# A change to a kernel

A Trainium2 kernel in raw Bass. Each change is traced through the code before it is run; then its result is given, and at the end why.

## The inputs

From the reference program:

~~~python
D_MODEL = 2048
BATCH = 1
SEQ = 256
DEPTH = 1
CTX_LEN = 256
GRID_W = 64
N_BRANCH = 4
BRANCH_W = D_MODEL // N_BRANCH
GROUP_W = 128
N_GROUPS = BRANCH_W // GROUP_W
N_IN_SLICES = 8
IN_W = N_IN_SLICES * BRANCH_W
POOL_WINDOWS = (2, 4, 8, 16)
CHUNK = 128
CONV_W = 4
LRU_C = 8.0
NA_HEADS = N_GROUPS
NA_HEAD_DIM = GROUP_W
NA_WIN_R = 8
NA_WIN_C = 16
D_FF = -(-(8 * D_MODEL) // (3 * 256)) * 256
EPS = 1e-6
NEG_INF = -1e30
kernel_name = "hybrid_pool_sgu_rglru_natten_gated_merge"
_drawn_inputs = setup_inputs
def setup_inputs(seed: int = 0) -> dict:
    key = jax.random.key(seed)
    ks = jax.random.split(key, 32)
    f32 = jnp.float32
    D = D_MODEL
    def nrm(k, shape, std):
        return jax.random.normal(k, shape, f32) * std
    a_c = jax.random.uniform(ks[21], (DEPTH, 2, BRANCH_W), f32, 0.9, 0.999)
    a_base = a_c ** (1.0 / LRU_C)
    return {
        "x": nrm(ks[0], (BATCH, SEQ, D), 1.0),
        "c": nrm(ks[1], (BATCH, D), 1.0),
        "ctx": nrm(ks[2], (BATCH, CTX_LEN, D), 1.0),
        "c_ctx": nrm(ks[3], (D,), 1.0),
        "w_mod": nrm(ks[4], (DEPTH, D, 6 * D), 0.5 * D ** -0.5),
        "b_mod": nrm(ks[5], (DEPTH, 6 * D), 0.02),
        "g_mix": 1.0 + nrm(ks[6], (DEPTH, D), 0.02),
        "g_ffn": 1.0 + nrm(ks[7], (DEPTH, D), 0.02),
        "g_final": 1.0 + nrm(ks[8], (D,), 0.02),
        "w_in": nrm(ks[9], (DEPTH, D, IN_W), D ** -0.5),
        "w_pool": nrm(ks[10], (DEPTH, N_GROUPS, GROUP_W, GROUP_W), GROUP_W ** -0.5),
        "pool_scale": 1.0 + nrm(ks[11], (DEPTH, BRANCH_W), 0.1),
        "gmlp_ln_g": 1.0 + nrm(ks[12], (DEPTH, BRANCH_W), 0.02),
        "w_sp": nrm(ks[13], (DEPTH, N_GROUPS, CHUNK, CHUNK), CHUNK ** -0.5),
        "b_sp": 1.0 + nrm(ks[14], (DEPTH, N_GROUPS, CHUNK), 0.1),
        "conv_w": nrm(ks[15], (DEPTH, CONV_W, BRANCH_W), CONV_W ** -0.5),
        "conv_b": nrm(ks[16], (DEPTH, BRANCH_W), 0.02),
        "w_rg": nrm(ks[17], (DEPTH, 2, N_GROUPS, GROUP_W, GROUP_W), GROUP_W ** -0.5),
        "b_rg": nrm(ks[18], (DEPTH, 2, BRANCH_W), 0.1),
        "w_ig": nrm(ks[19], (DEPTH, 2, N_GROUPS, GROUP_W, GROUP_W), GROUP_W ** -0.5),
        "b_ig": nrm(ks[20], (DEPTH, 2, BRANCH_W), 0.1),
        "lru_lam": jnp.log(a_base) - jnp.log1p(-a_base),
        "rpb": nrm(ks[22], (DEPTH, NA_HEADS, 2 * NA_WIN_R - 1, 2 * NA_WIN_C - 1), 0.1),
        "w_branch": nrm(ks[23], (DEPTH, N_BRANCH, BRANCH_W, D), BRANCH_W ** -0.5),
        "w_gate": nrm(ks[24], (DEPTH, D, N_BRANCH, D), D ** -0.5),
        "w_out": nrm(ks[25], (DEPTH, D, D), D ** -0.5),
        "w_ffn_gate": nrm(ks[26], (DEPTH, D, D_FF), D ** -0.5),
        "w_ffn_up": nrm(ks[27], (DEPTH, D, D_FF), D ** -0.5),
        "w_ffn_down": nrm(ks[28], (DEPTH, D_FF, D), D_FF ** -0.5),
    }
def setup_inputs(seed=0):
    import zlib
    import numpy as np
    out = dict(_drawn_inputs(seed))
    spreads = {}
    factors = {'g_mix': 5.79,
     'g_ffn': 33.597,
     'g_final': 23.021,
     'pool_scale': 14.576,
     'gmlp_ln_g': 67.16,
     'b_sp': 14.015,
     'b_rg': 23.971,
     'b_ig': 20.673,
     'rpb': 200.0,
     'conv_b': 10.387}
    for name, (base, spread) in spreads.items():
        noise = np.random.default_rng([zlib.crc32(name.encode()), seed]).standard_normal(out[name].shape)
        drawn = base * np.exp(spread * noise) if base else spread * noise
        out[name] = __import__('jax').numpy.asarray(drawn.astype(out[name].dtype))
    for name, factor in factors.items():
        out[name] = (out[name] * factor).astype(out[name].dtype)
    return out
~~~

## The kernel

This version passes the check below. Parts that the changes do not touch are left out, as marked.

~~~python
from contextlib import ExitStack
import numpy as np
import concourse.bass as bass
from concourse import mybir
F32 = mybir.dt.float32
F32R = mybir.dt.float32r
ALU = mybir.AluOpType
ACT = mybir.ActivationFunctionType
AX_X = mybir.AxisListType.X
P = 128
D = 2048
T = 256
KT = D // P
BW = 512
# ... lines 15 to 18 left out
RING = 4
# ... lines 20 to 29 left out
NDR = 7
PITCH = 128
START = []
for _q in range(4):
# ... lines 34 to 40 stand in the diff
BLK = NB * 8 + NB * 2
OUT0 = MIX0 + 4 * BLK
FFN0 = OUT0 + 4 * 8
LOOP0 = FFN0 + 16
PRE0 = LOOP0 + (FC - 2) * 24
# ... lines 46 to 52 stand in the diff
CST_MASK, CST_N = 128, 192
ATT_A, ATT_B = 32, 49
POOL_AT = (58, 60, 62, 64)
SMALL_MM = 67
MOD2_0, EARLY, MOD_TILES = 24, 3, 3 * KT
# ... lines 58 to 60 left out
class Own:
    def __init__(self, eng, sem):
        self.eng, self.sem, self.n, self.i, self.per = eng, sem, 0, None, 0
    def did(self, ins):
        ins.then_inc(self.sem, 1)
        self.n += 1
        return ins
# ... lines 68 to 70 left out
    def enter(self, i, first, per):
        self.i, self.per, self.n0 = i, per, self.n
        self.n -= first * per
    def leave(self, first, count):
        assert self.n + first * self.per - self.n0 == self.per, (self.n + first * self.per - self.n0, self.per)
        self.i = None
        self.n = self.n0 + count * self.per
def build(nc, x, c, ctx, c_ctx, w_mod, b_mod, g_mix, g_ffn, g_final, w_in, w_pool, pool_scale,
# ... lines 79 to 81 left out
    with ctxs:
# ... lines 83 to 97 left out
        PA = sb("PA", [P, P])
        PB = sb("PB", [P, PB_N])
# ... lines 100 to 108 left out
        ATT = sb("ATT", [P, 8704])
        XT = ATT[:, 0:8192].rearrange("p (s k t) -> p s k t", s=2, k=KT)
        PAROW = ATT[:, 8192:8320]
        PBROW = ATT[0:PB_N, 8320:8448]
        RP = ATT[0:NB * NDR, 8448:8576]
        KTT = ATT[:, 0:2048].rearrange("p (h t) -> p h t", h=G4)
        VAL = ATT[:, 2048:4096].rearrange("p (s n) -> p s n", s=4)
# ... lines 116 to 125 left out
        BR = sb("BR", [P, 12896])
        XTOK = BR[:, 0:8192].rearrange("p (s n) -> p s n", s=4)
        MROW = BR[:, 8192:9216]
        RAWX = BR[:, 9216:12288].rearrange("p (s e) -> p s e", s=3)
        CROW = BR[0:2 * KT, 8192:8320]
        SCP = BR[:, 12288:12800].rearrange("p (k n) -> p k n", k=KT)
# ... lines 132 to 160 left out
        ps = ctxs.enter_context(nc.psum_tensor("ps", [P, 8, BW], F32))
        def pair(b):
            return ps[:, b:b + 2, :]
        def mod_raw(p):
            slot = p % MOD_RING
            extra = (MR.rearrange("p s e -> p (s e)"), ACCM.rearrange("p s e -> p (s e)"), RAW[:, 2, :], RAW[:, 3, :])
            return RAWX[:, slot, :] if slot < 3 else extra[slot - 3]
        def flat(ap):
            return ap.rearrange("p (b e) -> p b e", b=2)
        toeplitz = nc.dram_tensor("toeplitz_rows", [NB * NDR * GRID * PITCH], F32, kind="Internal").ap()
        landed = [sem(f"piece_landed{s}") for s in range(RING)]
        mod1_landed = [sem(f"mod1_landed{s}") for s in range(MOD_RING)]
        keys_landed = [sem(f"keys_landed{s}") for s in range(2)]
        hi_done = sem("hi_done")
        lo_done = sem("lo_done")
        used = sem("piece_used")
        own_a, own_v = sem("act_own"), sem("dve_own")
        S = {}
        def s(name):
            if name not in S:
                S[name] = sem(name)
            return S[name]
        def view(w):
            return w.rearrange("(q t p) n -> p q t n", t=2, p=P)
        v_mod, v_in, v_out = view(w_mod[0]), view(w_in[0]), view(w_out[0])
# ... lines 186 to 189 left out
        @block.sync
        def _(sp):
            def mod_piece(p, view, q, col):
                if p >= MOD_RING:
# ... lines 194 to 204 stand in the diff
                             view[:, q, :, bass.ds(col, BW)]).then_inc(landed[j % RING], 16)
            sp.dma_start(CROW[0:KT, :], c[0].rearrange("(a n) -> a n", n=P)).then_inc(s("crow_in"), 16)
            sp.dma_start(CROW[KT:2 * KT, :], c_ctx.rearrange("(a n) -> a n", n=P)).then_inc(s("crow_in"), 16)
            sp.dma_start(CST[:, :], cst).then_inc(s("cst_in"), 16)
            tokens = (ctx[0, 0:P, :], ctx[0, P:T, :], x[0, 0:P, :], x[0, P:T, :])
            for k in range(4):
                sp.dma_start(XTOK[:, k, :], tokens[k]).then_inc(s(f"tokens{k}"), 16)
# ... lines 212 to 226 stand in the diff
                with sp.Fori(0, NB) as n:
                    for j in range(8):
                        piece(base + n * 8 + j, j, v_gate, j, n * D + f * BW)
            def branches(f, base):
                for j in range(8):
                    piece(base + 32 + j, j, v_branch, j, f * BW)
            with sp.Fori(0, 4) as f:
                gates(f, MIX0 + f * BLK)
                branches(f, MIX0 + f * BLK)
            with sp.Fori(0, 4) as n:
# ... lines 237 to 242 left out
            with sp.Fori(1, FC - 1) as m:
# ... lines 244 to 246 left out
                for j in range(8):
                    sp.wait_ge(lo_done, base + 8 + j + 1)
                    sp.dma_start(RAW[:, j % RING, :].rearrange("p (t n) -> p t n", t=2),
                                 v_fd[:, bass.ds(m * 2 - 2 + j % 2, 1), :, j // 2 * BW:j // 2 * BW + BW])\
                        .then_inc(landed[j % RING], 16)
# ... lines 252 to 260 left out
            for t in range(2):
                for n in (1, 0, 2, 3):
                    if n:
                        sp.wait_ge(s("rows_dve"), 3 * t + n)
                    else:
                        sp.wait_ge(s("rows_act"), t + 1)
                    sp.dma_start(out[0, t * P:(t + 1) * P, n * BW:(n + 1) * BW], OTOK[:, n, t, :]).then_inc(s(f"stored{t}"), 16)
            for t in range(2):
                sp.wait_ge(s(f"stored{t}"), 64)
        @block.gpsimd
        def _(pool):
# ... lines 272 to 280 left out
]
# ... lines 282 to 306 left out
            def mod_group(g, slots, ring, landed):
                for k in range(KT):
                    pool.wait_ge(s("mod_used"), g * KT + (k + 3 - ring))
                    pool.dma_start(slots[:, k % ring, :], w_mod[0, k * P:(k + 1) * P, bass.ds(2 * D + g * BW, BW)])\
                        .then_inc(s(f"{landed}{k % ring}"), 16)
# ... lines 312 to 327 left out
        def _(act):
            own = Own(act, own_a)
            def key_high(p):
                act.wait_ge(keys_landed[p % 2], 16 * (p // 2 + 1))
# ... lines 332 to 338 stand in the diff
            act.wait_ge(s("c_turned"), 1)
            act.activation(ST[:, 16:48], ps[:, 6, 0:2 * KT], ACT.Sigmoid).then_inc(s("sigc"), 1)
            def input_context(q):
                act.wait_ge(s("mod1_read"), 2 * (q // 2) + 2)
# ... lines 343 to 345 left out
                for k in (2 * q, 2 * q + 1):
                    i = act.activation(XT[:, 0, k, :], XT[:, 0, k, :], ACT.Identity, scale=A1[:, k, 1:2], bias=MC1[:, k, 1:2])
                i.then_inc(s("hc_float"), 1)
            def input_high(q):
                act.wait_ge(s("hc_float"), q + 1)
                act.wait_ge(s("h_float"), q + 1)
                act.activation(H[:, :, 2 * q:2 * q + 2, 0, :], XT[:, :, 2 * q:2 * q + 2, :], ACT.Copy).then_inc(s("h_hi"), 1)
            for k in range(4):
                act.wait_ge(s(f"tokens{k}"), 16)
                act.activation(ATT[:, k * D:(k + 1) * D], XTOK[:, k, :], ACT.Square, accum_out=ST[:, k:k + 1])\
                    .then_inc(s("ssq"), 1)
            act.wait_ge(s("ssq"), 4)
            act.activation(ST[:, 4:8], ST[:, 0:4], ACT.Sqrt, bias=EPSC[:, 0:1], scale=1.0 / D).then_inc(s("rms"), 1)
            for b in range(0, 16, 2):
                act.wait_ge(s("x_turned"), b + 1)
# ... lines 361 to 388 stand in the diff
                elif sl == S_POOL:
                    for b in range(2):
                        i = act.activation(ZP[:, 2 * b:2 * b + 2, PAD:PAD + T],
                                           ps[:, b, :].rearrange("p (g t) -> p g t", g=2), ACT.Copy)
                elif sl == S_V:
                    i = act.activation(V, pair(2), ACT.Copy)
                elif sl == S_U:
                    i = act.activation(flat(BR[:, 3104:4128]), pair(0), ACT.Copy)
                else:
                    act.wait_ge(s("pooled"), 1)
                    i = act.activation(flat(LG), pair(2), ACT.Copy)
                i.then_inc(s("win_read"), 1)
            def gate(f, n, b):
                act.wait_ge(used, f * BLK + (MIX0 + 8 * n + 8 + 4))
                if not isinstance(f, int):
                    act.wait_ge(s("merge_add"), f * 4 + (n + 1 - 4))
                elif n == 0:
                    act.wait_ge(s("att_out"), 4)
                elif n == 3:
# ... lines 408 to 421 stand in the diff
                if w == 55:
                    act.wait_ge(s("v_stats"), 1)
                    act.activation(ST[:, 32:34], ST[:, 28:32].rearrange("p (t e) -> p t e", e=2)[:, :, 1], ACT.Sqrt,
                                   bias=EPSC[:, 0:1]).then_inc(s("v_std"), 1)
                for half, w0 in enumerate((ATT_A, ATT_B)):
# ... lines 427 to 431 left out
                    if w == w0 + 11:
                        for u in range(4):
# ... lines 434 to 436 left out
                            act.activation(PT[:, u // 2, :, u % 2 * P:u % 2 * P + P],
                                           ps[:, 4 + u, :].rearrange("p (j t) -> p j t", j=4), ACT.Copy).then_inc(s("pt"), 1)
                    if w == w0 + 16:
                        for hh in range(2):
                            act.wait_ge(s("att_av"), 2 * half + hh + 1)
                            act.wait_ge(s("h_last_read"), 1)
                            act.activation(Y[:, 12 + 2 * half + hh, 0, :], ps[:, 4 + 2 * hh, 0:T], ACT.Copy).then_inc(s("att_hi"), 1)
                if w == SMALL_MM + 4:
                    act.wait_ge(s("pool_mm"), 1)
                    for g in range(G4):
                        act.activation(Y[:, g, 0, :], ps[:, 4 + g // 2, g % 2 * T:g % 2 * T + T], ACT.Copy,
                                       scale=PB[:, PB_PS + g:PB_PS + g + 1]).then_inc(s("pool_hi"), 1)
                if w == SMALL_MM + 5:
                    act.wait_ge(s("sgu_float"), 1)
                    act.activation(Y[:, 4:8, 0, :], YF, ACT.Copy).then_inc(s("sgu_hi"), 1)
                if w == 70:
                    act.wait_ge(s("gelu_arg"), 1)
                    act.activation(S4[:, 3, :], S4[:, 3, :], ACT.Sigmoid, scale=2.0 * (2.0 / np.pi) ** 0.5).then_inc(s("gelu_sig"), 1)
                for g in range(G4):
                    if w == LRU_AT[g] + 4:
                        for d in range(2):
# ... lines 458 to 464 left out
                            act.activation(LT[:, d, 0, :], ps[:, 4 + 2 * d, :], ACT.Sigmoid, bias=PB[:, PB_BR + col:PB_BR + col + 1]).then_inc(s("lru_r"), 1)
                            act.activation(LT[:, d, 1, :], ps[:, 5 + 2 * d, :], ACT.Sigmoid, bias=PB[:, PB_BI + col:PB_BI + col + 1]).then_inc(s("lru_i"), 1)
                    if w == LRU_AT[g] + 5:
                        for d in range(2):
# ... lines 469 to 471 left out
                            act.activation(LT[:, d, 2, :], LT[:, d, 0, :], ACT.Tanh, scale=LRC[:, 6, col:col + 1]).then_inc(s("lru_t"), 1)
                            act.activation(LT[:, d, 3, :], LT[:, d, 0, :], ACT.Exp, scale=LRC[:, 7, col:col + 1]).then_inc(s("lru_e"), 1)
# ... lines 474 to 476 left out
                            act.activation(LT[:, d, 2, :], LT[:, d, 2, :], ACT.Sqrt).then_inc(s("lru_s"), 1)
                    if w == LRU_AT[g] + 9:
                        act.wait_ge(s("lru_float"), g + 1)
# ... lines 480 to 486 stand in the diff
                for w in range(BLK):
                    high(f * (BLK // 4) + (MIX0 + w) // 4, w % 4)
                    if w in (11, 19, 27, 35):
                        n = (w - 11) // 8
                        gate(f, n, 2 * (n % 2))
                    if w == MG_TURN_AT + 5:
                        act.wait_ge(s("mg_turned"), f)
                        act.activation(MG[:, bass.ds(f - 1, 1), :].rearrange("p o (b e) -> p (o b) e", b=2), pair(6), ACT.Copy)\
                            .then_inc(s("mg_set"), 1)
            def merged(f):
                src = pair(6).rearrange("p b e -> p (b e)") if f == 3 else MG[:, f, :]
                return src.rearrange("p (k t) -> p k t", k=4)
            def merged_high(f):
# ... lines 500 to 503 left out
                act.wait_ge(used, MIX0 + 3 * BLK + 32 + 4)
                act.activation(HX[:, 4 * f:4 * f + 4, 0, :], merged(f), ACT.Copy).then_inc(s("mg_hi"), 1)
            def gate1_rows(half):
                act.wait_ge(s("gate1_spread"), 1)
                act.activation(GROWS[half], pair(4 + 2 * half).rearrange("p b e -> p (b e)"), ACT.Copy).then_inc(s("gate1_rows"), 1)
# ... lines 509 to 515 left out
            def x_columns(n):
                act.wait_ge(s("xm_turned"), n + 1)
                act.activation(XMT[:, 4 * n:4 * n + 4, :].rearrange("p k t -> p (k t)"),
                               pair(4 + 2 * (n % 2)).rearrange("p b e -> p (b e)"), ACT.Copy).then_inc(s("xmt_set"), 1)
# ... lines 520 to 538 left out
            act.activation(ST[:, 24:26], ST[:, 24:26], ACT.Sqrt, bias=EPSC[:, 0:1], scale=1.0 / D).then_inc(s("rms2"), 1)
            for q in range(8):
# ... lines 541 to 547 left out
                act.activation(HX[:, 2 * q:2 * q + 2, 0, :], flat(b), ACT.Copy).then_inc(s("h2_hi"), 1)
                high(FFN0 // 4, q + 2)
            def ffn_gate(m, last):
                act.wait_ge(used, last + 1 + 4)
# ... lines 552 to 555 left out
                act.activation(flat(SG), pair(0), ACT.Sigmoid).then_inc(s("ffn_sig"), 1)
            def hidden_high(m, hid=HID):
                act.wait_ge(s("hid_turned"), m + 1)
                act.activation(hid[:, :, 0, :], pair(2).rearrange("p b (k t) -> p (b k) t", k=2), ACT.Copy).then_inc(s("hid_hi"), 1)
# ... lines 560 to 579 left out
            for i in range(8):
# ... lines 581 to 588 left out
                if n == 3:
# ... lines 590 to 594 left out
                    act.activation(OTOK[:, 0, t, :], OTOK[:, 0, t, :], ACT.Copy, scale=ST[:, 10 + t:11 + t]).then_inc(s("rows_act"), 1)
        @block.vector
        def _(dve):
            own = Own(dve, own_v)
            tt, ts, stt = dve.tensor_tensor, dve.tensor_scalar, dve.scalar_tensor_tensor
            def key_low(p):
                dve.wait_ge(hi_done, p + 1)
                tt(LO[:, p % RING, :], RAW[:, p % 2, :], HI[:, p % RING, :], ALU.subtract).then_inc(lo_done, 1)
            def low(p, j):
                dve.wait_ge(hi_done, p + 1)
                tt(LO[:, j % RING, :], RAW[:, j % RING, :], HI[:, j % RING, :], ALU.subtract).then_inc(lo_done, 1)
            dve.memset(EPSC[:, :], EPS).then_inc(lo_done, 1)
            dve.memset(ST[:, 57:58], 0.0).then_inc(lo_done, 1)
            dve.memset(ST[:, 55:56], 0.0).then_inc(s("mod_used"), 1)
            dve.memset(ST[:, 56:57], 0.0).then_inc(s("mod_used"), 1)
            dve.memset(ST[:, 48:49], 0.0).then_inc(lo_done, 1)
            dve.memset(ST[:, 49:50], 0.0).then_inc(lo_done, 1)
            dve.memset(RP, 0.0).then_inc(s("rp_zero"), 1)
            own.did(dve.memset(SCP, 0.0)); own.wait()
            dve.wait_ge(s("cst_in"), 16)
            own.did(dve.reduce_sum(PICK, IDENT.rearrange("p (g j) -> p j g", g=4)[:, 0:2, :], AX_X)); own.wait()
            dve.wait_ge(lo_done, 4)
# ... lines 617 to 621 left out
            dve.tensor_copy(SCP[:, :, 0:2], SCF[:, :, :].rearrange("p w k -> p k w")).then_inc(s("sc_set"), 1)
            def mod1_columns(q, part):
                dve.wait_ge(s("mod1_turned"), 2 * q + part + 1)
                rows = ps[:, 7, 64 + 16 * q + 8 * part:72 + 16 * q + 8 * part].rearrange("p (k w) -> p k w", w=2)
                k0 = (1 - part) * KT + 4 * q
                bias = PA[:, PA_BMOD + k0:PA_BMOD + k0 + 4]
                tt(MC1[:, k0:k0 + 4, :], rows, bias.unsqueeze(2).to_broadcast([P, 4, 2]), ALU.add).then_inc(s("mod1_read"), 1)
                dve.wait_ge(s("mod1_read"), 2 * q + part + 1)
                if part == 0:
                    own.did(stt(A1[:, 4 * q:4 * q + 4, :], MC1[:, k0:k0 + 4, :], 1.0,
                                PA[:, PA_GMIX + 4 * q:PA_GMIX + 4 * q + 4].unsqueeze(2).to_broadcast([P, 4, 2]), ALU.add, ALU.mult))
# ... lines 633 to 640 left out
            def input_low(q):
                dve.wait_ge(s("h_hi"), q + 1)
                tt(H[:, :, 2 * q:2 * q + 2, 1, :], XT[:, :, 2 * q:2 * q + 2, :], H[:, :, 2 * q:2 * q + 2, 0, :],
                   ALU.subtract).then_inc(s("h_lo"), 1)
            dve.wait_ge(s("rms"), 1)
            own.did(dve.reciprocal(ST[:, 4:8], ST[:, 4:8])); own.wait()
            for k in range(4):
                ts(XTOK[:, k, :], XTOK[:, k, :], ST[:, 4 + k:5 + k], None, ALU.mult).then_inc(s("rows_scaled"), 1)
            for b in range(1, 16, 2):
                dve.wait_ge(s("x_turned"), b + 1)
# ... lines 651 to 670 stand in the diff
            own.did(dve.memset(ZP[:, :, 0:PAD], 0.0))
            own.did(dve.memset(ZP[:, :, PAD + T:ZW], 0.0))
            def split_low(hi_sem, n, lo, src, hi_ap, done):
                dve.wait_ge(s(hi_sem), n)
                tt(lo, src, hi_ap, ALU.subtract).then_inc(s(done), 1)
            def mod_tile(g, k, acc):
                if isinstance(g, int) and g < EARLY:
                    src = MR[:, k % 2, :]
                    dve.wait_ge(s(f"mod_landed{k % 2}"), g * (KT // 2 * 16) + 16 * (k // 2 + 1))
                else:
                    src = MR4[:, k % 4, :]
                    dve.wait_ge(s(f"mod4_landed{k % 4}"), g * (KT // 4 * 16) + 16 * (k // 4 + 1 - EARLY * KT // 4))
                if k:
                    dve.wait_ge(s("mod_used"), g * KT + (k + 2))
# ... lines 685 to 688 left out
            def mod_columns(g, bank):
# ... lines 690 to 693 left out
                tt(sums, sums, PA[:, bass.ds(g * 4 + 32, 4)], ALU.add).then_inc(s("mod_read"), 1)
            def straight(w):
                if MOD2_0 <= w < MOD2_0 + EARLY * KT:
# ... lines 697 to 699 left out
                if w == 20:
# ... lines 701 to 710 left out
                    own.did(ts(LRC[:, 5, :], PB[:, PB_LAM:PB_LAM + 8], -1.0, 0.0, ALU.mult, ALU.max)); own.wait()
# ... lines 712 to 734 left out
                if w == 54:
                    dve.wait_ge(s("win_read"), 6)
# ... lines 737 to 752 left out
                if w in POOL_AT:
                    g, win = POOL_AT.index(w), POOL_WINDOWS[POOL_AT.index(w)]
                    if g == 0:
                        dve.wait_ge(s("win_read"), 5)
# ... lines 757 to 767 left out
                if w == 69:
                    dve.wait_ge(s("win_read"), 8)
# ... lines 770 to 827 left out
                if w + 3 in LRU_AT:
                    g = LRU_AT.index(w + 3)
                    z = Z[:, g % 2, :].rearrange("p (s t) -> p s t", s=2)
                    dve.wait_ge(s("win_read"), 4)
# ... lines 832 to 835 left out
                    own.did(ts(z, LP[:, g, :, 0:T], PB[:, PB_CW + g:PB_CW + g + 1], PB[:, PB_CB + g:PB_CB + g + 1], ALU.mult, ALU.add))
                    for k in range(1, CONV):
                        own.wait()
                        i = stt(z, LP[:, g, :, k:k + T], PB[:, PB_CW + 4 * k + g:PB_CW + 4 * k + g + 1], z, ALU.mult, ALU.add)
# ... lines 840 to 843 left out
            def merge(f, n, b):
                dve.wait_ge(used, f * BLK + (MIX0 + 34 + 2 * n + 4))
                dve.wait_ge(s("gate_read"), f * 4 + (n + 1))
                m = flat(MG[:, 3, :])
                if n == 0:
                    if not isinstance(f, int):
                        dve.wait_ge(s("mg_turned"), f)
                    tt(m, pair(b), flat(S4[:, n, :]), ALU.mult).then_inc(s("merge_read"), 1)
                    dve.wait_ge(s("merge_read"), f * 4 + (n + 1))
                    dve.memset(ST[:, 54:55], 0.0).then_inc(s("merge_add"), 1)
                else:
                    tt(flat(S4[:, n, :]), pair(b), flat(S4[:, n, :]), ALU.mult).then_inc(s("merge_read"), 1)
# ... lines 856 to 862 stand in the diff
                    merge(0, (w - 101) // 2, (w - 101) % 4)
            dve.wait_ge(s("lru_lo"), 4)
            own.did(dve.tensor_copy(ACCB[:, 2, :], ACCM[:, 0, :]))
# ... lines 866 to 868 left out
            with dve.Fori(1, 4) as f:
                own.enter(f, 1, 3)
                for w in range(BLK):
                    low(f * BLK + (MIX0 + w), w % 4)
                    for t in MOD_AT[w]:
                        mod_tile(f * 3 + t // KT, t % KT, ACCB[:, t // KT, :])
# ... lines 875 to 885 left out
            def merged_low(f):
                src = pair(6).rearrange("p b e -> p (b e)") if f == 3 else MG[:, f, :]
                split_low("mg_hi", f + 1, HX[:, 4 * f:4 * f + 4, 1, :], src.rearrange("p (k t) -> p k t", k=4),
                          HX[:, 4 * f:4 * f + 4, 0, :], "mg_lo")
            def a2():
                dve.wait_ge(s("mod_read"), 12)
                stt(A2[:, :], MC2[:, 2 * KT:3 * KT], 1.0, PA[:, PA_GFFN:PA_GFFN + KT], ALU.add, ALU.mult).then_inc(s("a2"), 1)
# ... lines 893 to 896 left out
            def residual(n):
# ... lines 898 to 900 left out
                dve.wait_ge(used, OUT0 + 8 * n + 8 + 4)
                own.did(tt(TMP, pair(2 * (n % 2)), GROW[n].unsqueeze(1).to_broadcast([P, 2, BW]), ALU.mult)); own.wait()
# ... lines 903 to 950 left out
            def ffn_gated(m):
                dve.wait_ge(s("ffn_sig"), m + 1)
                tt(flat(TG), pair(0), flat(SG), ALU.mult).then_inc(s("ffn_gate_read"), 1)
            def hidden(m, last):
                dve.wait_ge(used, last + 1 + 4)
                dve.wait_ge(s("ffn_gate_read"), m + 1)
                tt(flat(HD), pair(2), flat(TG), ALU.mult).then_inc(s("hid_float"), 1)
# ... lines 958 to 961 left out
            def down(m, n, last):
                dve.wait_ge(used, last + 1 + 4)
                dve.wait_ge(s("down_read"), m * 4 + (n + 1))
                tt(flat(ACC[:, n, :]), pair(4 + 2 * (n % 2)), flat(ACC[:, n, :]), ALU.add).then_inc(s("down_read"), 1)
# ... lines 966 to 999 left out
            def final_down(n):
                dve.wait_ge(used, PRE0 + 16 + 2 * ENDING.index((FC - 1, n)) + 2 + 4)
                xm = XM[:, :, n * BW:(n + 1) * BW]
                own.did(tt(TMP, pair(4 + 2 * (n % 2)), GROW[n].unsqueeze(1).to_broadcast([P, 2, BW]), ALU.mult)); own.wait()
# ... lines 1004 to 1032 left out
            def last_rows(t):
                if t == 0:
                    dve.wait_ge(s("last_half"), 1)
                else:
                    dve.wait_ge(used, PRE0 + 32 + 4)
# ... lines 1038 to 1053 left out
        def _(pe):
            mm = pe.matmul
            def turn(o, src, start=True):
                n = src.shape[0]
                return mm(o, src, IDENT[0:n, 0:n], start=start, stop=True, is_transpose=True, skip_group_check=True)
            def rows3(o, wh, wl, xh, xl, first, last):
                mm(o, wh, xh, start=first, stop=False, skip_group_check=True)
                mm(o, wh, xl, start=False, stop=False, skip_group_check=True)
                return mm(o, wl, xh, start=False, stop=last, skip_group_check=True)
            def ready(p):
                pe.wait_ge(lo_done, p + 1 + 4)
            def weights(j, t, f):
                a = slice(t * BW + f * P, t * BW + f * P + P)
                return HI[:, j % RING, a], LO[:, j % RING, a]
            def piece(p, j, moving, outs, k0, first, last):
                ready(p)
                for t in range(2):
                    xh, xl = moving(k0 + t)
                    for f in range(4):
                        o, opens = outs(f)
                        i = rows3(o, *weights(j, t, f), xh, xl, first and t == 0 and opens, last and t == 1)
                i.then_inc(used, 1)
            def piece_rows(p, j, lhs, outs, k0, first, last):
                ready(p)
                for t in range(2):
                    wh, wl = HI[:, j % RING, t * BW:(t + 1) * BW], LO[:, j % RING, t * BW:(t + 1) * BW]
                    for q, o in enumerate(outs):
                        xh, xl = lhs(k0 + t, q)
                        mm(o, xh, wh, start=first and t == 0, stop=False, skip_group_check=True)
                        mm(o, xh, wl, start=False, stop=False, skip_group_check=True)
                        i = mm(o, xl, wh, start=False, stop=last and t == 1, skip_group_check=True)
                i.then_inc(used, 1)
            def halves(b):
                return lambda f: (ps[:, b + f // 2, f % 2 * T:f % 2 * T + T], f % 2 == 0)
            def banks(b):
                return lambda f: (ps[:, b + f, :], True)
            def both(k):
                return H[:, :, k, 0, :], H[:, :, k, 1, :]
            def only_x(k):
                return HX[:, k, 0, :], HX[:, k, 1, :]
            def turned_tokens(k, q):
# ... lines 1095 to 1097 left out
            pe.wait_ge(s("crow_in"), 32)
            turn(ps[:, 6, 0:2 * KT], CROW).then_inc(s("c_turned"), 1)
            for b in range(4):
                turn(ps[:, b, 0:P], IDENT).then_inc(used, 1)
# ... lines 1102 to 1109 stand in the diff
                    pe.wait_ge(s("xt_dve" if b % 2 else "xt_act"), b // 2 - 1)
                for k in range(4):
                    kk = b % 4 * 4 + k
                    m = turn(ps[:, b % 4, k * P:k * P + P], XTOK[:, b // 4, kk * P:kk * P + P], start=k == 0)
                m.then_inc(s("x_turned"), 1)
            def mod_pair(q, i):
# ... lines 1116 to 1126 stand in the diff
                pe.wait_ge(s("mrow"), 2 * q + part + 1)
                pe.wait_ge(s("params"), 1)
                if q + part:
                    pe.wait_ge(s("mod1_read"), 2 * q + part)
                for k in range(4):
                    c = 64 + 16 * q + 8 * part + 2 * k
                    m = mm(ps[:, 7, c:c + 2], MROW[:, part * BW + k * P:part * BW + (k + 1) * P], PICK,
                           start=True, stop=True, skip_group_check=True)
# ... lines 1135 to 1149 stand in the diff
                if 1 <= i < 5:
                    for b in range(4):
                        rows_turn(4 * (i - 1) + b)
                if i == 5:
# ... lines 1154 to 1172 stand in the diff
                for k in range(4):
                    i = turn(ps[:, bank, k * P:(k + 1) * P], acc[:, k * P:(k + 1) * P], start=k == 0)
                i.then_inc(s("mod_turned"), 1)
            def straight(w):
                if w in (44, 60):
                    g = (w - 44) // 16
                    pe.wait_ge(s("win_read"), (5, 7)[g])
# ... lines 1180 to 1186 stand in the diff
                    i.then_inc(s("wsp_turned"), 1)
                for half, w0 in enumerate((ATT_A, ATT_B)):
                    if w == w0:
                        pe.wait_ge(s("win_read"), 4)
# ... lines 1191 to 1194 left out
                        for u in range(4):
                            h, t = 2 * half + u // 2, u % 2
                            o = ps[:, 4 + u, :]
                            mm(o, QT[:, h, t * P:t * P + P], KTT[:, h, :], start=True, stop=False, skip_group_check=True)
                            mm(o[:, T:2 * T], IDENT, TB[:, h, 2 - 2 * t:6 - 2 * t, :], start=False, stop=True,
                               skip_group_check=True).then_inc(s("scores"), 1)
                    if w == w0 + 7:
                        for u in range(4):
                            pe.wait_ge(s("probs"), 4 * half + u + 1)
                            for j in range(4):
                                i = turn(ps[:, 4 + u, j * P:j * P + P], PR[:, u, j * P:j * P + P], start=j == 0)
                            i.then_inc(s("p_turned"), 1)
                    if w == w0 + 12:
                        for hh in range(2):
                            h = 2 * half + hh
                            pe.wait_ge(s("pt"), 4 * half + 2 * hh + 2)
                            for j in range(4):
                                i = mm(ps[:, 4 + 2 * hh, 0:T], VAL[:, j, h * P:h * P + P], PT[:, hh, j, :], start=j == 0,
                                       stop=j == 3, skip_group_check=True)
                            i.then_inc(s("att_av"), 1)
                if w == SMALL_MM:
                    pe.wait_ge(s("att_out"), 4)
                    pe.wait_ge(s("pooled"), 1)
                    for g in range(G4):
                        i = mm(ps[:, 4 + g // 2, g % 2 * T:g % 2 * T + T], SW[:, g, :], YF[:, g, :], start=g % 2 == 0,
# ... lines 1220 to 1223 left out
                    for t in range(2):
                        for g in range(G4):
                            i = mm(ps[:, 6 + t, g * P:g * P + P], V[:, t, g * P:g * P + P], WSPT[:, g, :], start=g == 0,
                                   stop=True, skip_group_check=True)
                    i.then_inc(s("sgu_mm"), 1)
                for g in range(G4):
                    if w == LRU_AT[g]:
                        pe.wait_ge(s("conv"), g + 1)
                        pe.wait_ge(s("pool_lo"), 4)
                        pe.wait_ge(s("sgu_float"), 1)
                        if g:
                            pe.wait_ge(s("lru_i"), 2 * g)
                        for d in range(2):
# ... lines 1237 to 1248 stand in the diff
                    pe.wait_ge(s("wspt"), 1)
                for j in range(8):
                    p = WIN0 + 8 * n + j
                    k0, first, last = 2 * j, j == 0, j == 7
# ... lines 1253 to 1265 stand in the diff
            def row_banks(b):
                return [ps[:, b, :], ps[:, b + 1, :]]
            def gate_group(base, n):
                for j in range(8):
                    piece_rows(base + 8 * n + j, j, tokens_of(HX), row_banks(2 * (n % 2)), 2 * j, j == 0, j == 7)
                    yield 8 * n + j
            def branch_group(base, n):
                for j in range(2):
                    piece_rows(base + 32 + 2 * n + j, 2 * n + j, tokens_of(Y), row_banks(2 * (n % 2)),
                               4 * n + 2 * j, j == 0, j == 1)
            def merged_turn(f):
                pe.wait_ge(s("merge_add"), f * 4 + 4)
                for k in range(4):
                    for t in range(2):
                        i = turn(ps[:, 6 + k // 2, k % 2 * T + t * P:k % 2 * T + t * P + P],
                                 MG[:, 3, t * BW + k * P:t * BW + (k + 1) * P], start=k % 2 + t == 0)
                i.then_inc(s("mg_turned"), 1)
            for n in range(NB):
                if n < 2:
                    pe.wait_ge(s("win_read"), 7 + n)
# ... lines 1286 to 1361 left out
            mm(ps[:, 4, 0:T], ONES, DG, start=True, stop=True).then_inc(s("rstd_spread"), 1)
# ... lines 1363 to 1397 left out
            pe.wait_ge(s("mod_used"), 16 * KT + 2)
# ... lines 1399 to 1404 left out
            def ending_half(i, q):
                m, n = ENDING[i]
                hid = HIDL if m == FC - 1 else HID
                for j in range(2):
# ... lines 1409 to 1415 left out
                    if q:
                        d.then_inc(used, 1)
# ... lines 1418 to 1449 left out
def kernel(**inputs):
# ... lines 1451 to 1455 left out
    for name, a in [(n, inputs[n]) for n in _INS] + [("cst", cst), ("rc", rc)]:
        a = np.ascontiguousarray(a)
        arrays[f"in_{name}"] = a
        args.append(nc.dram_tensor(f"in_{name}", a.shape, mybir.dt.from_np(a.dtype), kind="ExternalInput").ap())
    args.append(nc.dram_tensor("out_0", (1, T, D), F32, kind="ExternalOutput").ap())
# ... lines 1461 to 1463 left out
~~~

## The check

Each version is built for the chip and then run in the instruction-level simulator with its race detector on. The run must end, and the outputs must be finite and agree with the reference within bounds. A version can fail by a data race, a semaphore race, a deadlock, NaN or inf, wrong values, a read of memory that it has not written, or a refusal by the build. The simulator fills memory that was never written with NaN and refuses most reads of bytes that still belong to an earlier tile.

## Change 1, to the kernel above

~~~diff
--- before.py
+++ after.py
@@ -34,7 +34,10 @@
     for _j in range(16):
         if _j in (9, 13):
             START.append(("keys", _q, _j // 13))
+        if _q and _j in (3, 7):
+            START.append(("queries", _q - 1, _j // 7))
         START.append(("mod", _q, _j))
+START += [("queries", 3, 0), ("queries", 3, 1)]
 MOD_RING = 7
 WIN0 = 0
 MIX0 = WIN0 + 8 * 8
@@ -46,7 +49,7 @@
 LAST0 = PRE0 + 24
 ENDING = [(FC - 2, 0), (FC - 2, 1), (FC - 1, 0), (FC - 1, 1), (FC - 2, 2), (FC - 1, 2), (FC - 2, 3), (FC - 1, 3)]
 S_POOL, S_U, S_V, S_LRU, S_LG, S_Q, S_K, S_VAL = range(8)
-WIN_ORDER = (S_K, S_VAL, S_Q, S_LRU, S_POOL, S_V, S_U, S_LG)
+WIN_ORDER = (S_K, S_Q, S_VAL, S_LRU, S_POOL, S_V, S_U, S_LG)
 PA_BMOD, PA_GMIX, PA_GFFN = 0, 96, 112
 PB_PS, PB_CW, PB_CB, PB_BR, PB_BI, PB_LAM = 0, 4, 20, 24, 32, 40
 PB_N = 48
@@ -194,11 +197,11 @@
                     sp.wait_ge(s("mod1_used"), p - MOD_RING + 1)
                 sp.dma_start(mod_raw(p).rearrange("p (t n) -> p t n", t=2),
                              view[:, q, :, col:col + BW]).then_inc(mod1_landed[p % MOD_RING], 16)
-            def key_piece(p):
+            def input_piece(p, q, sl):
                 if p >= 2:
                     sp.wait_ge(lo_done, p - 2 + 1 + 4)
                 sp.dma_start(RAW[:, p % 2, :].rearrange("p (t n) -> p t n", t=2),
-                             v_in[:, p, :, S_K * BW:(S_K + 1) * BW]).then_inc(keys_landed[p % 2], 16)
+                             v_in[:, q, :, sl * BW:(sl + 1) * BW]).then_inc(keys_landed[p % 2], 16)
             def piece(p, j, view, q, col):
                 sp.wait_ge(lo_done, p + 1)
                 sp.dma_start(RAW[:, j % RING, :].rearrange("p (t n) -> p t n", t=2),
@@ -212,15 +215,17 @@
             for kind, q, j in START:
                 if kind == "mod":
                     mod_piece(16 * q + j, v_mod, j % 8, (1 - j // 8) * D + q * BW)
+                elif kind == "keys":
+                    input_piece(4 * q + j, 2 * q + j, S_K)
                 else:
-                    key_piece(2 * q + j)
+                    input_piece(4 * q + 2 + j, 2 * q + j, S_Q)
             for n, sl in enumerate(WIN_ORDER):
-                if n == 0:
+                if n < 2:
                     continue
                 for j in range(8):
-                    if n == 1 and j == 0:
-                        sp.wait_ge(lo_done, 8 + 4)
-                    if n == 1 and j in (2, 3):
+                    if n == 2 and j == 0:
+                        sp.wait_ge(lo_done, 16 + 4)
+                    if n == 2 and j in (2, 3):
                         sp.wait_ge(s("mod1_used"), 64)
                     piece(WIN0 + 8 * n + j, j, v_in, j, sl * BW)
             def gates(f, base):
@@ -332,7 +337,7 @@
                 act.wait_ge(used, p + 1)
                 act.activation(HI[:, p % RING, :], RAW[:, p % 2, :], ACT.Copy).then_inc(hi_done, 1)
             def high(base4, j):
-                act.wait_ge(landed[j % RING], base4 * 16 + 16 * (j // 4 + 1 - 8 // RING))
+                act.wait_ge(landed[j % RING], base4 * 16 + 16 * (j // 4 + 1 - 16 // RING))
                 act.wait_ge(used, base4 * 4 + j + 1)
                 act.activation(HI[:, j % RING, :], RAW[:, j % RING, :], ACT.Copy).then_inc(hi_done, 1)
             act.wait_ge(s("consts_set"), 1)
@@ -361,28 +366,33 @@
                 act.activation(XT[:, b // 8, b % 4 * 4:b % 4 * 4 + 4, b // 4 % 2 * P:b // 4 % 2 * P + P],
                                ps[:, b % 4, :].rearrange("p (k t) -> p k t", k=4), ACT.Copy).then_inc(s("xt_act"), 1)
             for q in range(4):
+                if q:
+                    for t in range(2):
+                        key_high(4 * q - 2 + t)
                 for part in range(2):
                     act.wait_ge(s("mod1_used"), 16 * q + 8 * part + 8)
                     if q:
                         act.wait_ge(s("mod1_turned"), 2 * q - 1 + part)
-                    act.activation(MROW[:, part * BW:(part + 1) * BW], ps[:, 4 + part, :], ACT.Copy).then_inc(s("mrow"), 1)
+                    act.activation(MROW[:, part * BW:(part + 1) * BW], ps[:, 6, :], ACT.Copy).then_inc(s("mrow"), 1)
                     if part == 0:
                         for t in range(2):
-                            key_high(2 * q + t)
+                            key_high(4 * q + t)
                 for t in range(2):
                     input_context(2 * q + t)
                     input_high(2 * q + t)
+            for t in range(2):
+                key_high(14 + t)
             def evac_win(n):
-                act.wait_ge(used, WIN0 + 8 * n + 8 + 4)
+                act.wait_ge(used, 14 + 4 if n == 0 else 8 * n + 8 + 4)
                 sl = WIN_ORDER[n]
-                if sl in (S_K, S_VAL, S_Q) and n < 2:
+                if n < 2:
                     act.wait_ge(s("h_lo"), 8)
                 if sl == S_K:
                     i = act.activation(KTT, ps[:, 0:4, :], ACT.Copy)
                 elif sl == S_VAL:
-                    i = act.activation(VAL, ps[:, 4:8, :], ACT.Copy)
+                    i = act.activation(VAL, ps[:, 0:4, :], ACT.Copy)
                 elif sl == S_Q:
-                    i = act.activation(flat(ATT[:, 4096:5120]), pair(0), ACT.Copy, scale=float(P) ** -0.5)
+                    i = act.activation(flat(ATT[:, 4096:5120]), pair(4), ACT.Copy, scale=float(P) ** -0.5)
                 elif sl == S_LRU:
                     for g in range(G4):
                         i = act.activation(LP[:, g, :, 2:2 + T], ps[:, 4 + g, :].rearrange("p (s t) -> p s t", s=2), ACT.Copy)
@@ -408,14 +418,16 @@
                     act.wait_ge(s("gelu_made"), 1)
                 act.activation(flat(S4[:, n, :]), pair(b), ACT.Sigmoid).then_inc(s("gate_read"), 1)
             def straight(w):
-                if w % 8 == 3 and 8 < w < 68:
+                if w == 17:
+                    evac_win(0)
+                if w % 8 == 3 and w < 68:
                     evac_win(w // 8 - 1)
                 if w == 18:
                     act.wait_ge(s("params"), 1)
                     own.did(act.activation(LRC[:, 0, :], PB[:, PB_LAM:PB_LAM + 8], ACT.Abs))
                     own.wait()
                     act.activation(LRC[:, 1, :], LRC[:, 0, :], ACT.Exp, scale=-1.0).then_inc(s("explam"), 1)
-                if w == 22:
+                if w == 38:
                     act.wait_ge(s("wsp_turned"), 1)
                     act.activation(flat(BR[:, 11360:11872])[:, :, :], ps[:, 2, :].rearrange("p (b e) -> p b e", b=2), ACT.Copy)\
                         .then_inc(s("wspt"), 1)
@@ -480,7 +492,7 @@
                         act.activation(Y[:, 8 + g, 0, :], HS, ACT.Copy).then_inc(s("lru_hi"), 1)
                 if w in (75, 83, 91, 99):
                     gate(0, (w - 75) // 8, 2 * ((w - 75) // 8 % 2))
-            for w in range(8, 104):
+            for w in range(16, 104):
                 high((WIN0 + w) // 4, w % 4)
                 straight(w)
             with act.Fori(1, 4) as f:
@@ -651,20 +663,25 @@
                 dve.tensor_copy(XT[:, b // 8, b % 4 * 4:b % 4 * 4 + 4, b // 4 % 2 * P:b // 4 % 2 * P + P],
                                 ps[:, b % 4, :].rearrange("p (k t) -> p k t", k=4)).then_inc(s("xt_dve"), 1)
             dve.wait_ge(s("params_turned"), 1)
-            own.did(dve.tensor_copy(PA[:, :], ps[:, 6, 0:P]))
-            own.did(dve.tensor_copy(PB[:, :], ps[:, 7, 0:PB_N]))
+            own.did(dve.tensor_copy(PA[:, :], ps[:, 4, 0:P]))
+            own.did(dve.tensor_copy(PB[:, :], ps[:, 5, 0:PB_N]))
             own.wait()
             dve.memset(ST[:, 51:52], 0.0).then_inc(s("params"), 1)
             for q in range(4):
+                if q:
+                    for t in range(2):
+                        key_low(4 * q - 2 + t)
                 for part in range(2):
                     mod1_columns(q, part)
                     if part == 0:
                         for t in range(2):
-                            key_low(2 * q + t)
+                            key_low(4 * q + t)
                 for t in range(2):
                     input_float(2 * q + t)
                 for t in range(2):
                     input_low(2 * q + t)
+            for t in range(2):
+                key_low(14 + t)
             dve.memset(ST[:, 52:53], 0.0).then_inc(s("h_free"), 1)
             own.did(dve.memset(LP[:, :, :, 0:2], 0.0))
             own.did(dve.memset(LP[:, :, :, 2 + T:LW], 0.0))
@@ -856,7 +873,7 @@
                     dve.wait_ge(s("merge_read"), f * 4 + (n + 1))
                     dve.wait_ge(s("merge_add"), f * 4 + n)
                     tt(m, m, flat(S4[:, n, :]), ALU.add).then_inc(s("merge_add"), 1)
-            for w in range(8, 104):
+            for w in range(16, 104):
                 low(WIN0 + w, w % 4)
                 straight(w)
                 if w in (101, 103):
@@ -1102,8 +1119,8 @@
             def params_turn():
                 pe.wait_ge(s("rows_in"), 16 * 9)
                 pe.wait_ge(s("siluc"), 1)
-                turn(ps[:, 6, 0:P], PAROW)
-                turn(ps[:, 7, 0:PB_N], PBROW).then_inc(s("params_turned"), 1)
+                turn(ps[:, 4, 0:P], PAROW)
+                turn(ps[:, 5, 0:PB_N], PBROW).then_inc(s("params_turned"), 1)
             def rows_turn(b):
                 pe.wait_ge(s("rows_scaled"), b // 4 + 1)
                 if b >= 4:
@@ -1116,11 +1133,11 @@
                 part, p = i // 4, 16 * q + 2 * i
                 for p1 in (p, p + 1):
                     pe.wait_ge(mod1_landed[p1 % MOD_RING], 16 * (p1 // MOD_RING + 1))
-                if q and i % 4 == 0:
-                    pe.wait_ge(s("mrow"), 2 * q - 1 + part)
+                if i % 4 == 0 and q + part:
+                    pe.wait_ge(s("mrow"), 2 * q + part)
                 for g in range(4):
                     k = 4 * (i % 4) + g
-                    m = mm(ps[32 * g:32 * g + 32, 4 + part, :], SCP[:, k, :], mod_raw(p + g // 2)[:, g % 2 * BW:(g % 2 + 1) * BW],
+                    m = mm(ps[32 * g:32 * g + 32, 6, :], SCP[:, k, :], mod_raw(p + g // 2)[:, g % 2 * BW:(g % 2 + 1) * BW],
                            start=i % 4 == 0, stop=i % 4 == 3, skip_group_check=True, tile_position=(0, 32 * g))
                 m.then_inc(s("mod1_used"), 2)
             def mod1_turn(q, part):
@@ -1135,15 +1152,38 @@
                 m.then_inc(s("mod1_turned"), 1)
             def keys(q):
                 for j in range(2):
-                    p, k0 = 2 * q + j, 4 * q + 2 * j
-                    pe.wait_ge(s("h_lo"), p + 1)
+                    p = 4 * q + j
+                    pe.wait_ge(s("h_lo"), 2 * q + j + 1)
                     ready(p)
                     for t in range(2):
+                        k = 4 * q + 2 * j + t
                         for f in range(4):
-                            i = rows3(ps[:, f, :], *weights(p, t, f), *both(k0 + t), p + t == 0, p == 7 and t == 1)
+                            i = rows3(ps[:, f, :], *weights(p, t, f), *both(k), k == 0, k == KT - 1)
                             if t == 1 and f == 3:
                                 i.then_inc(used, 1)
                             yield
+            def queries(q):
+                for j in range(2):
+                    p = 4 * q + 2 + j
+                    if q + j == 0:
+                        pe.wait_ge(s("params"), 1)
+                    ready(p)
+                    for t in range(2):
+                        k = 4 * q + 2 * j + t
+                        for f in range(4):
+                            o, opens = halves(4)(f)
+                            i = rows3(o, *weights(p, t, f), *only_x(k), k == 0 and opens, k == KT - 1)
+                            if t == 1 and f == 3:
+                                i.then_inc(used, 1)
+                            yield
+            def keys_and_queries():
+                for q in range(4):
+                    yield from keys(q)
+                    yield from queries(q)
+            work = keys_and_queries()
+            def deal(n):
+                for _ in range(n):
+                    next(work)
             pe.wait_ge(s("sc_set"), 1)
             for i in range(8):
                 mod_pair(0, i)
@@ -1154,19 +1194,16 @@
                     params_turn()
                 if i == 6:
                     mod1_turn(0, 0)
+            mod1_turn(0, 1)
             for q in range(1, 4):
-                work = keys(q - 1)
                 for i in range(8):
                     mod_pair(q, i)
-                    if i == 0:
-                        mod1_turn(q - 1, 1)
                     if i == 5:
                         mod1_turn(q, 0)
-                    for _ in range(3 * (2 <= i < 7)):
-                        next(work)
-                next(work)
-            mod1_turn(3, 1)
-            for _ in keys(3):
+                    deal((5 * (q > 1), 5 * (q > 1), 3, 3, 4, 3, 3, 3)[i])
+                mod1_turn(q, 1)
+                deal(3)
+            for _ in work:
                 pass
             def mod_turn(g, acc, bank):
                 pe.wait_ge(s("mod_used"), g * KT + (KT + 2))
@@ -1180,7 +1217,7 @@
                     mod_turn(g, ACCM[:, g % 2, :], 0)
                 if w in (47, 63):
                     pe.wait_ge(s("mod_read"), (w - 31) // 16)
-                if w == 18:
+                if w == 34:
                     pe.wait_ge(s("small_in"), 16 * 7)
                     for g in range(G4):
                         i = turn(ps[:, 2, g * P:g * P + P], SW[:, 4 + g, :], start=g == 0)
@@ -1237,12 +1274,13 @@
                             mm(ps[:, 4 + 2 * d, :], SW[:, 8 + 4 * d + g, :], Z[:, g % 2, :], start=True, stop=True)
                             mm(ps[:, 5 + 2 * d, :], SW[:, 16 + 4 * d + g, :], Z[:, g % 2, :], start=True, stop=True)\
                                 .then_inc(s("lru_mm"), 1)
-            win_wait = {2: 1, 3: 2, 4: 3, 5: 1, 6: 5, 7: 6}
+            win_wait = {2: 1, 3: 2, 4: 3, 5: 3, 6: 5, 7: 6}
             for n, sl in enumerate(WIN_ORDER):
-                if n == 0:
+                if n < 2:
                     continue
-                if n == 1:
+                if n == 3:
                     pe.wait_ge(s("mrow"), 8)
+                    pe.wait_ge(s("mod1_read"), 8)
                 if n in win_wait:
                     pe.wait_ge(s("win_read"), win_wait[n])
                 if n == 5:
@@ -1253,13 +1291,14 @@
                     if sl == S_LRU:
                         piece(p, j, both, banks(4), k0, first, last)
                     elif sl == S_VAL:
-                        piece_rows(p, j, turned_tokens, [ps[:, 4 + q, :] for q in range(4)], k0, first, last)
+                        piece_rows(p, j, turned_tokens, [ps[:, q, :] for q in range(4)], k0, first, last)
                     elif sl == S_V:
                         piece_rows(p, j, lambda k, q: turned_tokens(k, 2 + q), [ps[:, 2 + q, :] for q in range(2)], k0, first, last)
                     else:
                         piece(p, j, only_x, halves(2 if sl == S_LG else 0), k0, first, last)
                     straight(8 * n + j)
                     if sl == S_LRU and j == 7:
+                        pe.wait_ge(s("win_read"), 3)
                         mm(ps[:, 3, 0:2], IDENT, CST[:, 0:2], start=True, stop=True, skip_group_check=True).then_inc(s("h_last_read"), 1)
             def tokens_of(src):
                 return lambda k, q: (src[:, k, 0, q * P:q * P + P], src[:, k, 1, q * P:q * P + P])
~~~

### Trace

1. Hunks in order.
- `START` gains `("queries", q, j)` entries: SP issue order.
- `WIN_ORDER` becomes K, Q, VAL, LRU, POOL, V, U, LG.
- `input_piece(p, q, sl)`: `RAW[p % 2]`, `keys_landed`, `lo_done`.
- SP skips n < 2 and waits `lo_done` 20 at n == 2.
- `high` offset becomes `16 // RING`.
- ACT start loop: `MROW` from bank 6 only, 16 `key_high` calls. Evacuations: VAL from banks 0-3, Q from 4-5. Hook w 17 added, w 22 moved to 38, loop from 16.
- DVE: `PA`/`PB` from banks 4/5, 16 `key_low` calls, loop from 16.
- PE: `params_turn` banks 4/5, `mod_pair` bank 6, new `queries`, `deal`, turn order, wsp at w 34, `win_wait`, `h_last_read` guard.

2. Piece order. SP issues (keys,0,0), (keys,0,1), then in q = 1 at j = 3 and 7 (`3 // 7` = 0, `7 // 7` = 1) queries 0, then keys 1, and so on, ending with queries 3. Numbers `4 * q + j` and `4 * q + 2 + j` give 0, 1, 2, ... 15. ACT `key_high`: q=0 gives 0,1; q=1 gives 2,3,4,5; q=2 6-9; q=3 10-13; then 14,15. DVE matches. So each count in `hi_done`, `lo_done` and `used` names the right piece.

3. Does a RAW or HI slot get overwritten early? `sp.wait_ge(lo_done, p - 2 + 1 + 4)` means piece p-2 was subtracted, and four startup memsets give the offset 4. `act.wait_ge(used, p + 1)` means piece p-4 was consumed, four identity turns giving that offset. At p=16, `lo_done` 20 covers pieces 14 and 15 in RAW 0 and 1. RAW 2 and 3 wait for `mod1_used` 64, which is 4 × 8 pairs × 2. Closed.

4. `high` at w=16: base4 = 4, so 64 + 16·(0+1-4) = 16, the first landing on `landed[0]`. At w=103: 25·16 - 48 = 352, i.e. landing 22; slot 3 got pieces 19, 23, ..., 103, which is 22. Every later count shifts the same way.

5. Does `deal` run out or starve? Each of `keys` and `queries` yields 16 times, 128 in total. q=1 deals 0,0,3,3,4,3,3,3 = 19, then 3: 22. q=2 deals 29 + 3: 54. q=3 reaches 86. The final loop drains 42. No StopIteration.

6. Deadlock, q=1. ACT starts with `key_high(2)`, `key_high(3)`, needing `used` 3 and 4: true from the start. Pieces 2 and 3 land after `lo_done` 5 and 6, which come from q=0. `mod_pair(1, 4)` waits `mrow` 3; ACT needs `mod1_used` 24, from pairs 0-3. PE's dealt steps before that need `h_lo` 1, which needs `mod1_read` 2; `mod1_turn(0, 1)` precedes the q loop. `mod1_turn(1, 1)` waits `mrow` 4, behind `key_high(4)` and `(5)`, needing `used` 6, so pieces 0 and 1. They end at step 16, and 19 are dealt by then. Closed.

7. Deadlock, q=2. ACT's `key_high(6)`, `(7)` need `used` 7 and 8, pieces 2 and 3, steps 17-32. Cumulative: 22, then 27 at i=0, 32 at i=1. So piece 3 is issued before `mod_pair(2, 4)` waits `mrow` 5. It is sufficient, since the increment is attached to step 32. SP's keys(2,0), p=8, waits `lo_done` 11 (piece 6), which needs `used` 7 only; mod pieces up to 40 are already issued and PE's i=0 and i=1 need 32-35. `mod1_turn(2, 1)` needs pieces 4 and 5, step 48, with 51 dealt.

8. q=3: i=1 reaches 64, so pieces 6 and 7 are done for `key_high(10)`, `(11)`. Before `mod1_turn(3, 1)`, 83 covers piece 9 at step 80. The tail pieces 14 and 15 wait `lo_done` 17 and 18 at SP, pieces 12 and 13, whose highs need `used` 13 and 14, pieces 8 and 9. No cycle.

9. Bank 6. `c_turned` data is read before `sc_set` by the visible sigmoid; the other computation is left out, but `SCP` derives from it and PE waits `sc_set`. Reuse: `if i % 4 == 0 and q + part: pe.wait_ge(s("mrow"), 2 * q + part)` means the previous row copy finished. ACT reads after `mod1_used` `16q + 8part + 8`, which is that part's four pairs. Could `MROW` be overwritten under a turn? ACT waits `mod1_turned` 2q-1+part, the same part one q earlier. Closed.

10. Banks 4/5. `params_turn` writes there, DVE copies, then increments `params` after `own.wait()`. The first `queries` piece waits `params`. Bank 7 now holds only mod1 columns, and each turn after the first waits `mod1_read`, so PE never writes while DVE reads.

11. Accumulation in `queries`: `halves(4)` opens f=0 (bank 4) and f=2 (bank 5) at k == 0. The Trainium skill (PSUM page) says the first flag clears the whole bank's bits on the quadrants it writes, here all four, so f=1 and f=3 overwrite cleared columns and later products add. No other matmul touches banks 4/5 until LRU. Interleaved mod products sit in bank 6, turns in 7. `keys` opens four separate banks.

12. Operands of `queries(q)`: HX columns k up to 4q+3. `keys(q)` on the same queue waited `h_lo` 2q+2, which covers k 0..4q+3. No unwritten read, given HX is the x half; that declaration is left out, but the original Q branch used `only_x` too.

13. Evacuation. w=17: `14 + 4` = 18 counts piece 13, the last key piece. w=19: `8 + 8 + 4` = 20 counts piece 15, the last query piece. Both wait `h_lo` 8, since `KTT` and the Q range of `ATT` overlay `XT`. VAL lacks that wait but is later on ACT's queue. w=27 gives `evac_win(2)`, w=67 `evac_win(7)`.

14. Bank hand-over. VAL in 0-3 waits `win_read` 1 (K). LRU in 4-7 waits 2 (Q), `mrow` 8 and `mod1_read` 8. POOL in 0-1 waits 3 (VAL). V in 2-3 waits 3 and `wspt`. Does PE hang at n=2? ACT must reach w=17, needing pieces 16, 17 landed and `used` 18, all independent of n=2 consumption. At w=31 the new `win_read` 3 is met by ACT at w=27, needing `used` 28.

15. wsp at w=34 writes bank 2 during POOL (banks 0-1), after VAL was read. ACT copies it at w=38, before V starts at 40 behind `wspt`. `WSPT` is used at `SMALL_MM`. Thresholds 4, 5, 6, 8 of `win_read` elsewhere name LRU, POOL, V, LG, whose positions stay. The hooks printed for w 8-15 contained only `evac_win(0)`, now moved.

16. `h_free` now follows `key_low(15)`; that needs `used` 16 from PE piece 11, which no printed line ties to `h_free`. The gpsimd lines are left out, with their semaphores keeping their meaning.

17. Weighing: no fault follows from the printed lines. The tightest place is PE's step 32 at q=2, i=1, against `key_high(7)` and `mrow` 5; `deal((5 * (q > 1), 5 * (q > 1), ...` closes it with the exact count. The riskiest new access, Q in banks 4/5, is closed by `params` at entry and `win_read` 2 at exit. The forecast is a pass, with left-out pool lines as residue.

Verdict before the run: it passes the check (chance of passing: 84 in 100).

### Result

The version deadlocked.

~~~text
DeadlockException: Deadlock detected!
simulate(): machine quiescent with 31 timeline(s) still parked — deadlock:
  core 0 I-1311: parked on SemWait { wait: SyncWait { sync_type: semaphore, id: 154, ant_name: Some("x_turned"), wait_mode: sem_ge_imm, wait_value: Some(13), wait_reg: None }, receive_overhead_ns: 8 }
  core 0 I-2769: parked on SemWait { wait: SyncWait { sync_type: semaphore, id: 154, ant_name: Some("x_turned"), wait_mode: sem_ge_imm, wait_value: Some(14), wait_reg: None }, receive_overhead_ns: 7 }
[cut]
~~~

## Trying a fix

The message, which is cut, shows `x_turned` waits for 13 and 14. These are ACT's at `b` = 12 and DVE's at `b` = 13, so PE finished only `rows_turn(0)` to `rows_turn(11)`. The last four follow `mod_pair(0, 4)`. The changed guard `if i % 4 == 0 and q + part:` makes that pair wait for `mrow` 1, because both parts now share bank 6. ACT raises `mrow` only after its loop has passed `x_turned` 13 and 15, which closes the cycle. The wait protects bank 6 and must stay, so one repair is to put all sixteen row turns ahead of `mod_pair(0, 4)`. Moving each group one pair earlier does so and keeps the single bank. The later `mrow` waits, recounted, have no such cycle in the printed lines.

~~~diff
--- before.py
+++ after.py
@@ -1188,7 +1188,7 @@
             for i in range(8):
                 mod_pair(0, i)
-                if 1 <= i < 5:
+                if i < 4:
                     for b in range(4):
-                        rows_turn(4 * (i - 1) + b)
+                        rows_turn(4 * i + b)
                 if i == 5:
                     params_turn()
~~~

The last row turns now follow `mod_pair(0, 3)`. They need the scaled rows and earlier copies, none of which waits on a later pair in the printed lines. ACT then finds `mod1_used` 8 and raises `mrow` 1 for pair 4. The dealt steps still give 32, 48, 64 and 80 in time. The remaining risk is a second fault hidden so far, in the left-out pool lines or the moved evacuations; a pass is likelier. Chance of passing: 80 in 100.

The patched version passed the check.

The pass confirms that putting the last token turns ahead of `mod_pair(0, 4)`'s wait ends the deadlock; the patched version was not run on a chip. It cures the fault and keeps the shared bank and its wait. `mod_pair(0, 1)` now queues behind the first four turns. "All sixteen row turns" overstates the need: ACT's last trip, b = 14, waits through `act.wait_ge(s("x_turned"), b + 1)` for 15, so fifteen suffice.

## Why change 1 failed

The deciding rule comes from the code: PE issues in program order, so a wait placed ahead of work that its own producer needs can never be met. Before the change, q = 0 took no such wait, and part 1 had its own bank through `4 + part`. A chip would hang too (not run): the Trainium skill's page on debugging hangs lists unsatisfiable semaphore waits as a cause.

The trace in hindsight. Step 9 stopped short. It quoted `if i % 4 == 0 and q + part: pe.wait_ge(s("mrow"), 2 * q + part)` and rightly accepted it as protection for bank 6, but it did not ask whether the producer could run at q = 0, part = 1. Step 6 began the deadlock walk at q = 1, and steps 7 and 8 went on to q = 2 and 3; no step walked the first trip.

The printed code showed the fault: `if 1 <= i < 5:` stands after `mod_pair(0, i)`, and ACT's loop over the token turns stands before its first `mrow`.

The deal counts of steps 5 to 8 recount correctly, but they concern later trips. Step 17 ranked PE's step 32 as the tightest place, which was false, and its statement that no fault follows from the printed lines was false too.

To carry over. When two phases are merged into one PSUM bank and a wait on the evacuation is added to cover it, walk the first trip on the evacuating engine and check that whatever it needs from PE before that evacuation is issued by PE ahead of the wait.
